# A change to a kernel

A Trainium2 kernel in raw Bass. Each change is traced through the code before it is run; then its result is given, and at the end why.

## The inputs

From the reference program:

~~~python
D_MODEL = 1024
BATCH = 1
SEQ = 256
DEPTH = 2
EPS = 1e-6
M_HEADS = 4
M_DH = D_MODEL // 8
M_W = M_HEADS * M_DH
M_CHUNK = 128
CONV_K = 4
B_HEADS = 8
B_DH = D_MODEL // 16
B_W = B_HEADS * B_DH
MOBA_BLOCK = 256
MOBA_TOPK = 3
MOBA_QCHUNK = 64
C_HEADS = 8
C_DH = D_MODEL // 16
C_VDH = 2 * C_DH
C_W = C_HEADS * C_VDH
C_QBLOCK = 128
PEER_HEADS = 8
PEER_NKEYS = 128
PEER_N = PEER_NKEYS * PEER_NKEYS
PEER_DK = 256
PEER_TOPK = 16
PEER_TOK_CHUNK = 128
IN_EVEN = 4 * M_W + 2 * M_HEADS + 3 * B_W
MIX_EVEN = M_W + B_W
IN_ODD = 4 * C_HEADS * C_DH + C_HEADS * C_VDH
N_EVEN = (DEPTH + 1) // 2
N_ODD = DEPTH // 2
DEPTH_2 = 1
HEAD_DIM = 64
MEM_LEN = 256
GRID_W = 64
NA_HEADS = D_MODEL // (2 * HEAD_DIM)
NA_WIN_ROWS = 8
NA_WIN_COLS = 16
DIL_PAIRS = ((128, 1), (512, 4), (2048, 16))
DIL_GROUPS = len(DIL_PAIRS)
DIL_HEADS_PER_GROUP = D_MODEL // (4 * HEAD_DIM)
DIL_HEADS = DIL_GROUPS * DIL_HEADS_PER_GROUP
DIL_BLOCK = 128
MEM_HEADS = 4
T5_BUCKETS = 32
T5_MAX_DIST = 1024
def setup_inputs(seed=0):
    out = dict(first_inputs(seed))
    for name, value in second_inputs(seed + 1).items():
        if name != "x":
            out[name + "_2"] = value
    return out
def setup_inputs(seed=0):
    import zlib
    import numpy as np
    out = dict(_drawn_inputs(seed))
    spreads = {}
    factors = {'norm_mix_g': 2.987,
     'ev_igate_b': 8.0,
     'ev_mnorm_g': 2.896,
     'ev_qn_g': 3.937,
     'ev_kn_g': 5.23,
     'od_qn_g': 4.071,
     'od_kn_g': 3.066,
     'g_mix_2': 2.908,
     'qk_gain_2': 3.791,
     't5_table_2': 3.173,
     'g_mem_2': 8.0,
     'b_r1_2': 50.44,
     'b_r2_2': 27.112,
     'od_onorm_g': 3.363,
     'na_rpb_2': 5.596,
     'g_ffn_2': 8.0}
    for name, (base, spread) in spreads.items():
        noise = np.random.default_rng([zlib.crc32(name.encode()), seed]).standard_normal(out[name].shape)
        drawn = base * np.exp(spread * noise) if base else spread * noise
        out[name] = jnp.asarray(drawn.astype(out[name].dtype))
    for name, factor in factors.items():
        out[name] = (out[name] * factor).astype(out[name].dtype)
    return out
~~~

## The kernel

This version passes the check below. Parts that the changes do not touch are left out, as marked.

~~~python
import math
from contextlib import ExitStack
import numpy as np
import concourse.bass as bass
from concourse import mybir
F32 = mybir.dt.float32
U32 = mybir.dt.uint32
ALU = mybir.AluOpType
ACT = mybir.ActivationFunctionType
AX = mybir.AxisListType
P = 128
HALF = P // 2
D = 1024
S = 256
T = S // P
KT = D // P
EPS = 1e-6
NEG = -1e30
RING = 4
CH = 512
# ... lines 21 to 27 left out
PEER_H, NKEYS, TOPK = 8, 128, 16
# ... lines 29 to 31 left out
PICKS = 2 * UNITS * TOPK
ROWS = 8
DIAGS = 8
IN1, OUT1, WQ1 = 12, 4, 8
PARTS = IN1 + OUT1 + WQ1
# ... lines 37 to 43 stand in the diff
FULL = CAP
PIECES = 12
C_ID, C_DIST, C_MASKT, C_NAM, C_BLK, C_IOTA = 0, 128, 512, 768, 832, 960
C_SEL = C_IOTA + P
C_N = C_SEL + 1
# ... lines 49 to 60 left out
def shape_constants():
# ... lines 62 to 65 left out
    c[:, C_DIST:C_DIST + 3 * P] = np.where(dist >= 0, dist, -NEG)
# ... lines 67 to 85 left out
    for g, (win, dil) in enumerate(DIL_PAIRS):
        dmask[:, g] = np.where((rel % dil == 0) & (n <= win // 2), 0, NEG)
    return c, onehot, dmask
def weight_stream():
# ... lines 90 to 92 left out
    for n in (2, 3, 0, 1):
        slots.append(("ada", view("ada_w", 0, n * CH), [("part", n), ("quarters", n)]))
    vecs = [("vec", view("ada_w", l, n * CH), [("sum" if l == 0 or n >= 10 else "row", l, n)])
            for l in range(2) for n in range(12) if l or n >= 4]
    for i in MIX_VECS:
        vecs[i] = ("mix", vecs[i][1], [("part", vecs[i][2][0][2]), ("fold", *vecs[i][2][0][1:])])
    def rows(name, w, c0, dst):
# ... lines 100 to 142 left out
def attention_segments(stage, v):
# ... lines 144 to 147 left out
    def unit(chunk, base, parts):
        u = len(units)
        units.append(dict(chunk=chunk, base=base, n=len(parts), first=len(segs)))
        for i, (qt, kt, b, bias, val) in enumerate(parts):
# ... lines 152 to 160 left out
def last_segments(v):
# ... lines 162 to 168 left out
    for h in range(NA_HEADS):
        bias = [na_bias[:, h, (2 - 2 * t) * GRID_W:(2 - 2 * t) * GRID_W + S] for t in range(T)]
        home = (flat_y, flat_h)[h // 4][:, h % 4 * CH:(h % 4 + 1) * CH]
        seg(h, 0, 4, h, bias, (zn, 64 * h), home, 0, [stat[:, 2 * h + t:2 * h + t + 1] for t in range(T)])
    wide = [spare[:, 0:3 * CH], spare[:, 3 * CH:6 * CH], flat_y[:, 0:3 * CH], flat_h[:, 0:3 * CH]]
    for pair in range(2):
        for g in range(DIL_GROUPS):
            for h in (2 * pair, 2 * pair + 1):
# ... lines 177 to 179 left out
                seg(NA_HEADS + h, 8, 14, i, bias, (zn, 512 + 64 * i), wide[h][:, g * CH:(g + 1) * CH], free,
                    [stat[:, 16 + 6 * h + 3 * t + g:17 + 6 * h + 3 * t + g] for t in range(T)], g == 0, g == DIL_GROUPS - 1)
    for h in range(MEM_HEADS):
        home = (flat_y[:, 3 * CH:4 * CH], flat_h[:, 3 * CH:4 * CH], work[:, 0:CH], work[:, CH:2 * CH])[h]
# ... lines 184 to 186 left out
def program(nc, a, out):
    ctx = ExitStack()
    with ctx:
        ctx.enter_context(nc.allow_non_contiguous_dma(reason="small parameter columns"))
        def sb(name, shape, dt=F32):
            return ctx.enter_context(nc.sbuf_tensor(name, shape, dt))
        def sem(name):
            return ctx.enter_context(nc.semaphore(name))
        x = sb("x", [P, T, D])
        h = sb("h", [P, T, D])
        y_g2 = sb("y_g2", [P, 4 * D])
        y = y_g2[:, 0:T * D].rearrange("p (t n) -> p t n", t=T)
        g2 = y_g2[:, T * D:4 * D].rearrange("p (l n) -> p l n", l=2)
        hT = sb("hT", [P, KT, S])
        mod = sb("mod", [P, 5 * D])
        arena = sb("arena", [P, 32768])
        ring = arena[:, 0:RING * KT * CH].rearrange("p (r n) -> p r n", r=RING)
        zbuf = arena[:, 16384:24576]
        tk = arena[:, 24576:30720]
# ... lines 206 to 212 stand in the diff
        convw = cst[:, C_CONV:C_CONV + 32].rearrange("p (c n) -> p c n", c=8)
        gate_w = cst[:, C_GATE:C_GATE + 64].rearrange("p (k c) -> p k c", k=KT)
        gw36 = cst[:, C_ROUTE:C_ROUTE + 288].rearrange("p (k c) -> p k c", k=KT)
        ada_rows = sb("ada_rows", [P, 3, CH])
        small = sb("small", [P, 64])
        nmax = sb("nmax", [P, 8])
        den = sb("den", [P, 8])
        eps = sb("eps", [P, 1])
        ones1 = sb("ones1", [P, 1])
        rbias = cst[:, C_GATE:C_GATE + 36]
        modc = cst[:, C_GATE + 48:C_GATE + 64]
        lam_rows = sb("lam_rows", [P, 4, 64])
        onorm_t = sb("onorm", [P, P])
        onorm = onorm_t[:, :]
        ident = cst[:, C_ID:C_ID + P]
        quarter = cst[:, C_SEL:C_SEL + 1]
        flat_h = h[:, :, :].rearrange("p t n -> p (t n)")
        mix_part = [flat_h[:, CH:2 * CH], flat_h[:, 3 * CH:4 * CH]]
        ada_part = [work[:, 0:CH], work[:, CH:2 * CH]]
        dist = cst[:, C_DIST:C_DIST + 3 * P]
        maskT = cst[:, C_MASKT:C_MASKT + S]
        na_mask = cst[:, C_NAM:C_NAM + GRID_W]
        blk = cst[:, C_BLK:C_BLK + P]
        iota_cap = cst[:, C_IOTA:C_IOTA + CAP]
        iota = cst[:, C_IOTA:C_IOTA + TOPK]
        memv = ada_rows[:, 0, :].rearrange("p (t n) -> p t n", t=T)
        mem_rows = [y[:, 0, :], h[:, 0, :]]
        rowbuf = [arena[:, 2048 * b:2048 * (b + 1)] for b in ROW_HOMES]
        ring1 = [mod[:, 0:2048], tk[:, 4096:6144]]
        ring2 = [work[:, :], ring1[1]]
        zq = zbuf[:, 0:1024].rearrange("p (h n) -> p h n", h=C_HEADS)
        zk = zbuf[:, 1024:3072].rearrange("p (h n) -> p h n", h=C_HEADS)
        zv = zbuf[:, 3072:5120].rearrange("p (t n) -> p t n", t=T)
        zt1 = zbuf[:, 5120:5632].rearrange("p (b c n) -> p b c n", b=2, c=2)
        squares = [work[:, 512 * b:512 * (b + 1)] for b in range(2)]
        soft = [[work[:, 0:512], work[:, 512:1024], h[:, t, 0:512], h[:, t, 512:1024]] for t in range(T)]
        softT = [work[:, 1536:2048], zbuf[:, 5632:6144]]
        root64 = work[:, 1024:1536]
        na_bias = mod[:, 2048:5120].rearrange("p (h j) -> p h j", h=NA_HEADS)
        dil_bias = tk[:, 0:12 * 384].rearrange("p (i j) -> p i j", i=12)
        def zt(c):
            b, c = (zbuf, c) if c < 16 else (mod, c - 16)
            return b[:, c * S:(c + 1) * S]
        def zt2(c):
            b, c = (zbuf, c) if c < 16 else (mod, c - 16)
            return b[:, c * S:(c + 2) * S]
        def chunks(c, n):
            b, c = (zbuf, c) if c < 16 else (mod, c - 16)
            return b[:, c * S:(c + n) * S].rearrange("p (c n) -> p c n", c=n)
        zn = zbuf[:, 4096:4096 + T * 1536].rearrange("p (t n) -> p t n", t=T)
        gp = ctx.enter_context(nc.psum_tensor("gp", [P, 2, 512], F32))
        sp_ = ctx.enter_context(nc.psum_tensor("scores", [P, 2, 512], F32))
# ... lines 265 to 270 left out
        loaded = sem("loaded")
        c_ready = sem("c_ready")
        w_landed = [sem(f"w_landed{i}") for i in range(RING)]
# ... lines 274 to 298 left out
        x_ready = sem("x_ready")
# ... lines 300 to 377 left out
        r_mm = sem("r_mm")
# ... lines 379 to 381 left out
        p_in = [sem(f"p_in{i}") for i in range(AHEAD)]
        p_used = sem("p_used")
        e_up = sem("e_up")
        e_act = sem("e_act")
        e_sig = sem("e_sig")
        e_down = sem("e_down")
# ... lines 388 to 393 stand in the diff
        sel_ready = sem("sel_ready")
        gath_done = sem("gath_done")
        selt_done = sem("selt_done")
        selt_moved = sem("selt_moved")
# ... lines 398 to 407 left out
        for n, (name, _, _) in enumerate(slots):
# ... lines 409 to 412 left out
        place, before, use, taken, held = [], [], [], {}, [0] * RING
        for n, (name, _, _) in enumerate(slots):
            kind = name if name == "ada" else "vec" if name in ("vec", "mix") else "last" if name in ("in2", "out2") else "query" if name == "wq0" else "lead"
            order = turns_of[kind]
            r = order[taken.get(kind, 0) % len(order)]
            taken[kind] = taken.get(kind, 0) + 1
# ... lines 419 to 423 left out
        for m, n in enumerate(phase_slots["in0"]):
# ... lines 425 to 435 left out
        order += [(n, t) for t in range(T) for n in phase_slots["out2"]]
        group_of = {grp: g for g, grp in enumerate(order)}
# ... lines 438 to 492 left out
        def last_bank(i):
            return (sp_ if i < 8 or i // 2 % 2 else gp)[:, i % 2, :]
# ... lines 495 to 497 left out
        def norm_bank(stage_name, b):
            return op[:, 1, :] if stage_name == "moba" else (sp_[:, 0, :], sp_[:, 1, :], op[:, 0, :])[b]
# ... lines 500 to 511 left out
        picks = zbuf[:, 6144:8192]
# ... lines 513 to 534 left out
        EXP_ROWS = [{row + 2: u for row, (u, stage) in rows.items() if stage == 4} for rows in PICK_ROWS]
# ... lines 536 to 543 left out
        ml_rows = tk[0:4, 3072:3072 + 9 * S].rearrange("p (r n) -> p r n", r=9)
        I_, F_, A_, E_, B_, G_, NM_, EM_, ONE_ = (ml_rows[:, i, :] for i in range(9))
        ml_cols = small[:, 0:16].rearrange("p (c t h) -> p c t h", c=2, t=T)
        t5_hot = tk[0:T5_BUCKETS, 5376:5376 + TW]
        t5_mask = flat_y[0:DIL_HPG, 0:3 * TW]
# ... lines 549 to 554 stand in the diff
        route = zbuf[:, 6400:6400 + 256]
        route_u = zbuf[:, 6656:6688].bitcast(U32)
        hot0 = zbuf[:, 6688:6704].rearrange("p (t n) -> p t n", t=T)
        hot1 = zbuf[:, 6704:6720].rearrange("p (t n) -> p t n", t=T)
        picked_in = zbuf[:, 6720:6784].rearrange("p (t n) -> p t n", t=T)
        w_in = zbuf[:, 7064:7128].rearrange("p (t n) -> p t n", t=T)
        picked = zbuf[:, 6800:6864].rearrange("p (t n) -> p t n", t=T)
        rank = zbuf[:, 6864:6928].rearrange("p (t n) -> p t n", t=T)
        w_over = zbuf[:, 6928:6992].rearrange("p (t n) -> p t n", t=T)
        below = zbuf[:, 6992:7056].rearrange("p (t n) -> p t n", t=T)
        over = zbuf[:, 7056:7058]
        flag = zbuf[:, 7058:7059].bitcast(U32)
        all_ones = gvec[:, 0:P]
        earlier = gvec[:, P:2 * P]
        xe = mod[:, 0:1024].rearrange("p (k n) -> p k n", k=KT)
        eout = mod[:, 1024:2048]
        selT = mod[:, 2048:2304].rearrange("p (t n) -> p t n", t=T)
        sel = mod[:, 2304:2560].rearrange("p (t n) -> p t n", t=T)
        selg = mod[:, 2560:2816].rearrange("p (t n) -> p t n", t=T)
        hid = mod[:, 2816:3328].rearrange("p (f n) -> p f n", f=4)
        hid_rows = mod[:, 3328:3840]
# ... lines 576 to 579 left out
        def spill_view(s, j):
            return moe_slot[s].rearrange("p (k c) -> p k c", k=KT if j < 2 else 4)
        def spill_src(j, e):
            v = w_e[j].rearrange("e (k p) n -> p e k n", p=P)
            if isinstance(e, int):
                return v[:, e, :, :]
            return v[:, bass.ds(e, 1), :, :].rearrange("p o k n -> p (o k) n")
        def piece_place(q, n):
            if isinstance(q, int) and q == 0 and n < AHEAD:
                return n
# ... lines 590 to 599 stand in the diff
            return a["moe_pieces"][bass.ds(q, 1), n, :, :].rearrange("o p n -> p (o n)")
# ... lines 601 to 607 stand in the diff
                    slot_free(sync, before[n])
                sync.dma_start(ring[:, place[n], :], a["w_slots"][n]).then_inc(w_landed[place[n]], 16)
            for n in range(phase_slots["in2"][0]):
                load_weights(n)
            sync.wait_ge(h_ready, T)
            sync.wait_ge(y_ready, 1)
            for q in range(q_of(T, 2)):
                if q == WQ1:
                    sync.wait_ge(sub_done, 4 + PEER_H)
                    sync.dma_start(keys, a["peer_keys"][1].rearrange("c n d -> n c d")).then_inc(loaded, 16)
# ... lines 618 to 621 left out
            sync.wait_ge(x_ready, T + 5)
            for t in range(T):
                sync.dma_start(mem_rows[t], a["mem_2"][0][t * P:(t + 1) * P, :]).then_inc(loaded, 16)
# ... lines 625 to 628 left out
            for n in range(phase_slots["in2"][0], phase_slots["in2"][0] + RING):
                sync.wait_ge(vsum, rows_left(place[n]))
                sync.dma_start(ring[:, place[n], :], a["w_slots"][n]).then_inc(w_landed[place[n]], 16)
            for n in range(phase_slots["in2"][0] + RING, len(slots)):
                load_weights(n)
            def first_piece(n):
                sync.dma_start(moe_slot[n], piece_src(0, n)).then_inc(p_in[n], 16)
            def next_piece(q, n):
                r = piece_place(q, n)
                sync.dma_start(moe_slot[r], piece_src(q, n)).then_inc(p_in[r], 16)
            for n in range(2):
# ... lines 640 to 653 stand in the diff
            for n in range(PIECES):
                sync.wait_ge(p_used, PIECES + n - (AHEAD if n < AHEAD - MOE_RING else MOE_RING) + 1)
                next_piece(1, n)
            with sync.Fori(2, QUADS) as q:
                for n in range(PIECES):
                    sync.wait_ge(p_used, q * PIECES + (n - MOE_RING + 1))
                    next_piece(q, n)
            for n in range(4):
                sync.wait_ge(scat_read, 4 * (QUADS - 1) + 2 * n + 2)
# ... lines 663 to 665 left out
            with sync.If(sync.value_load(flag[0:1, 0:1], min_val=0, max_val=2 * S) > 0):
                sync.wait_ge(p_used, PIECES * QUADS)
                for s in range(MOE_RING):
                    e, j = divmod(s, 3)
                    sync.dma_start(spill_view(s, j), spill_src(j, e)).then_inc(p_in[s], 16)
                with sync.Fori(1, N_EXP // 2) as i:
                    for s in range(MOE_RING):
# ... lines 673 to 677 left out
                        sync.dma_start(spill_view(s, j), spill_src(j, i * 2 + e)).then_inc(p_in[s], 16)
                sync.wait_ge(x_ready, 6 * T + 1)
# ... lines 680 to 684 left out
        def _(pool):
# ... lines 686 to 690 left out
            def load_gain(n, src):
                if n >= 1:
                    pool.wait_ge(gvec_used, T * n)
                row = bass.AP(tensor=src.tensor, offset=src.offset, ap=[[0, P], [1, D]])
                pool.dma_start(gvec[:], row).then_inc(gvec_in, 16)
            def gate_and_square():
                pool.wait_ge(sig_done, 1)
                pool.wait_ge(lam_in, 48)
                pool.tensor_tensor(mo_sig, mo_sig, mnorm.unsqueeze(1).to_broadcast([P, T, CH]), ALU.mult).then_inc(sig_done, 1)
                pool.wait_ge(mm_read, M_HEADS)
                for t in range(T):
                    pool.tensor_tensor(h[:, t, 0:CH], y[:, t, 0:CH], y[:, t, 0:CH], ALU.mult).then_inc(hn_sq, 1)
            def divide_causal():
                for j in range(len(causal)):
                    pool.wait_ge(d_inv, j + 1)
                    for t in range(T):
                        rows = causal_logits(j, t)
                        k = 2 * (j % 4) + t
                        ins = pool.tensor_tensor(rows, rows, den[:, k:k + 1].to_broadcast([P, (t + 1) * P]), ALU.mult)
                    ins.then_inc(scale_ready, 1)
            def divide_last():
                for sg in last_segs:
                    u = sg["u"]
                    pool.wait_ge(d_inv, U0 + u + 1)
                    rows = sg["home"].rearrange("p (t n) -> p t n", t=T)
                    inv = den_last[:, 2 * u:2 * u + 2].unsqueeze(2).to_broadcast([P, T, S])
                    pool.tensor_tensor(rows, rows, inv, ALU.mult).then_inc(scale_ready, 1)
# ... lines 718 to 737 left out
            pool.dma_start(lam_rows[:], bass.AP(tensor=a["od_lam"].tensor, offset=0, ap=[[0, P], [64, 4], [1, 64]])).then_inc(lam_in, 16)
# ... lines 739 to 763 left out
            pool.wait_ge(x_ready, 4 * T + 1)
# ... lines 765 to 776 left out
        def _(pe):
            def project(name, part=slice(None), tile=None):
                for n in phase_slots[name][part]:
# ... lines 780 to 783 left out
                    for j, grp in enumerate(groups):
# ... lines 785 to 789 left out
                        bank = gp[:, g % 2, :]
                        if grp[0] == "part":
# ... lines 792 to 796 left out
                        elif grp[0] == "fold":
# ... lines 798 to 801 left out
                            mm = pe.matmul(bank[r:r + 1, :], ident[0:24, 12 * l + m:12 * l + m + 1], ada_b[:, :], start=False, stop=True)
                        elif grp[0] == "quarters":
# ... lines 804 to 806 left out
                            mm = pe.matmul(bank, ident[0:24, m:m + 1].to_broadcast([24, P]), ada_b[:, :], start=False, stop=True)
# ... lines 808 to 815 left out
                        elif grp[0] == "rows":
# ... lines 817 to 831 left out
                                mm = pe.matmul(bank[:, 0:S], hT[:, k, P:S], w[:, k, grp[1]:grp[1] + S],
                                               start=k == 0, stop=k == KT - 1)
                        else:
                            for c in range(2):
                                for k in range(KT):
                                    mm = pe.matmul(bank[:, c * S:(c + 1) * S], w[:, k, grp[1] + c * P:grp[1] + (c + 1) * P],
                                                   hT[:, k, :], start=k == 0, stop=k == KT - 1)
                        mm.then_inc(gemm_done, 1)
            def keep_clock(name, n):
                pe.wait_ge(gemm_moved, last_group[name])
                for _ in range(n):
                    pe.matmul(gp[:, 0, :], ident, cst[:, 0:512], start=True, stop=True)
            turned = [0]
            def turn(src, halves=2):
                for t in range(T):
                    turn_rows(src[:, t, :], halves)
            def turn_rows(rows, halves=2):
                for b in range(halves):
                    n = turned[0]
                    if n >= 2:
                        pe.wait_ge(turn_moved, n - 1)
                    for c in range(4):
                        k = 4 * b + c
                        mm = pe.transpose(tp[:, n % 2, c * P:(c + 1) * P], rows[:, k * P:(k + 1) * P], ident)
# ... lines 856 to 861 left out
            def turn_normed(t, normed):
                for b in range(2):
# ... lines 864 to 866 left out
                    for c in range(4):
                        k = 4 * b + c
                        mm = pe.transpose(tp[:, n % 2, c * P:(c + 1) * P], h[:, t, k * P:(k + 1) * P], ident)
# ... lines 870 to 882 left out
            def head_spread(stage_name, i):
# ... lines 884 to 888 left out
                for half in range(2):
                    r = 32 * j + 16 * half
                    mm = pe.matmul(tp[64 * half:64 * (half + 1), i % 2, :], ident[:, r:r + 1].to_broadcast([P, 64]),
# ... lines 892 to 930 left out
            def last_values(p):
                for i in (2 * p, 2 * p + 1):
# ... lines 933 to 937 left out
                    for c in range(T):
                        rows, c0 = sg["v"]
# ... lines 940 to 1009 left out
            def causal_values(p):
                for j in (2 * p, 2 * p + 1):
# ... lines 1012 to 1014 left out
                    rows, c0 = causal[j]["v"]
# ... lines 1016 to 1077 left out
            def mlstm():
                pe.wait_ge(silu_done, 8)
                pe.wait_ge(gates_c, 1)
                def scores(hh):
# ... lines 1082 to 1088 left out
                    pe.matmul(sp_[:, hh % 2, S:S + P], k[:, P:S], q[:, P:S], start=True, stop=True).then_inc(mm_s, 1)
# ... lines 1090 to 1115 left out
            def turn_keys(l):
                if l == 0:
                    pe.wait_ge(keys_in, 16)
                else:
                    pe.wait_ge(loaded, 16 * (NLOADS + 1))
# ... lines 1121 to 1195 left out
            def part(t, p):
# ... lines 1197 to 1212 left out
            def sum_squares(t, j):
                pe.wait_ge(d_sq, 4 * t + j + 1)
                pe.matmul(sp_[32 * j:32 * (j + 1), 0, :], blk[:, 48:80], squares[j % 2], start=True, stop=True).then_inc(d_sqsum, 1)
# ... lines 1216 to 1342 left out
            pe.wait_ge(loaded, 16 * NLOADS)
# ... lines 1344 to 1376 left out
            for m in range(RING):
# ... lines 1378 to 1390 left out
            keep_clock("wq0", 6)
# ... lines 1392 to 1396 left out
            project("out2", tile=0)
            project("out2", slice(0, 1), tile=1)
            turn_normed(0, 4 * T + 1)
            project("out2", slice(1, 2), tile=1)
            hT_ready()
            route_tile(0)
            turn_normed(1, 5 * T + 1)
            hT_ready()
            route_tile(1).then_inc(r_mm, 1)
# ... lines 1406 to 1412 stand in the diff
                    for b in range(2):
                        if not (isinstance(i, int) and e2 == 0):
                            pe.wait_ge(e_act, i * 4 + (2 * e2 + b - 1))
                        bank = (sp_ if j == 0 else gp)[:, b, :]
# ... lines 1417 to 1422 left out
                pe.wait_ge(p_in[s0 + 2], i * 16 + (loop[s0 + 2] + 16))
                w = moe_slot[s0 + 2].rearrange("p (k c) -> p k c", k=4)
                pe.wait_ge(e_act, i * 4 + (2 * e2 + 2))
                for t in range(T):
                    for n in range(2):
                        if not (isinstance(i, int) and e2 == 0):
# ... lines 1429 to 1431 left out
                            mm = pe.matmul(bank, aT[:, f, t * P:(t + 1) * P], w[:, f, n * 512:(n + 1) * 512],
                                           start=f == 0, stop=f == 3)
                        mm.then_inc(e_down, 1)
            pe.wait_ge(r_done, 1)
            pe.matmul(tp[:, 0, 0:N_EXP], earlier, picked[:, 0, :], start=True, stop=True)
            pe.matmul(tp[:, 0, N_EXP:2 * N_EXP], all_ones, picked[:, 0, :], start=True, stop=False)
            pe.matmul(tp[:, 0, N_EXP:2 * N_EXP], earlier, picked[:, 1, :], start=False, stop=True).then_inc(rank_done, 1)
            keep_clock("out2", 1)
            def first(p):
                return isinstance(p, int) and p == 0
            def gather_pair(p):
                pe.wait_ge(sel_ready, p + 1)
                if not first(p):
                    pe.wait_ge(xe_moved, p + 1)
                for k in range(KT):
# ... lines 1447 to 1452 left out
            def up(p):
# ... lines 1454 to 1458 left out
                for j in range(2):
                    for kk in range(4):
# ... lines 1461 to 1463 left out
                        r = piece_place(p, n)
                        pe.wait_ge(p_in[r], piece_landed(p, n))
                        w = moe_slot[r].rearrange("p (e k c) -> p e k c", e=QUAD, k=2)
                        for k in range(2):
                            for e in range(QUAD):
                                c = slice(e * CAP, (e + 1) * CAP)
                                mm = pe.matmul(gp[c, j, :], xe[:, 2 * kk + k, c], w[:, e, k, :],
                                               start=kk + k == 0, stop=kk == 3 and k == 1, skip_group_check=True)
                        mm.then_inc(p_used, 1)
            def turn_hidden(p):
                pe.wait_ge(up_act, p + 1)
                for f in range(4):
                    mm = pe.transpose(gp[:, 0, f * P:(f + 1) * P], hid_rows[:, f * P:(f + 1) * P], ident)
# ... lines 1477 to 1485 left out
            def scatter_piece(n):
                pe.wait_ge(down_moved, QUADS + n)
                if n == 0:
                    pe.wait_ge(selt_moved, QUADS * 2)
                for t in range(T):
                    if n >= 2:
                        pe.wait_ge(scat_read, 4 * (QUADS - 1) + 2 * (n - 2) + t + 1)
                    pe.matmul(piece_bank(n, t), selT[:, t, :], eout[:, n * S:(n + 1) * S], start=True, stop=True).then_inc(scat_done, 1)
            def turn_sel(p, before):
                pe.wait_ge(sel_ready, p + 1)
                for t in range(T):
                    if before:
                        pe.wait_ge(scat_read, p * 4 - (1 - t))
                    pe.transpose(tp[:, t, 0:P], selg[:, t, :], ident).then_inc(selt_done, 1)
            def down(p):
                pe.wait_ge(hid_moved, p + 1)
                if not first(p):
                    pe.wait_ge(down_moved, p)
# ... lines 1504 to 1514 stand in the diff
                        scatter_piece(b)
            gather_pair(0)
            pe.wait_ge(over_ready, 1)
            pe.matmul(tp[:, 1, 0:1], all_ones, over[:, 0:1], start=True, stop=True).then_inc(over_sum, 1)
# ... lines 1519 to 1524 left out
            with pe.Fori(1, QUADS - 1) as p:
# ... lines 1526 to 1531 left out
            last = QUADS - 1
# ... lines 1533 to 1537 left out
            with pe.If(pe.value_load(flag[0:1, 0:1], min_val=0, max_val=2 * S) > 0):
                pe.wait_ge(scat_read, 4 * QUADS + 4)
                pe.wait_ge(down_moved, QUADS + 3)
# ... lines 1541 to 1546 left out
        def _(act):
# ... lines 1548 to 1552 left out
            def move(name, part=slice(None), tile=None):
                for n in phase_slots[name][part]:
                    for i, grp in enumerate(slots[n][2]):
# ... lines 1556 to 1559 left out
                        bank = gp[:, g % 2, :]
                        if grp[0] == "part":
                            dst = (mix_part if name == "mix" else ada_part)[grp[1] % 2]
                        elif grp[0] == "quarters":
                            dst = mod[:, grp[1] * CH:(grp[1] + 1) * CH]
                        elif grp[0] == "sum":
                            _, l, m = grp
                            dst = mod[:, m * CH:(m + 1) * CH] if m < 10 else g2[:, l, (m - 10) * CH:(m - 9) * CH]
# ... lines 1568 to 1721 left out
            def move_keys(l):
                act.wait_ge(keys_t, l + 1)
                act.activation(keysT, sp_[:, 1, 0:S].rearrange("p (c n) -> p c n", c=2), ACT.Copy).then_inc(keys_m, 1)
# ... lines 1725 to 1732 left out
            def exp_scores(u):
                act.wait_ge(top_ready, u + 1)
                part = gate[:, col(TOPK * u):col(TOPK * u) + TOPK]
                act.activation(part, part, ACT.Exp).then_inc(gate_e, 1)
            weighed = [0]
            def weigh_row(n):
# ... lines 1739 to 1746 left out
                act.activation(diag[:, n % DIAGS, :], ident, ACT.Copy, scale=coef[:, c:c + 1]).then_inc(diag_ready, 1)
# ... lines 1748 to 1758 left out
            def first_layer_rows():
                for s in range(2, 126):
# ... lines 1761 to 1765 left out
                    if s >= 26 and (s - 26) % 4 == 0 and (s - 26) // 4 < 6:
                        i = (s - 26) // 4
                        act.wait_ge(ada_spread, i + 1)
                        act.activation(mod[:, (4 + i) * CH:(5 + i) * CH], gp[:, i % 2, :], ACT.Copy).then_inc(ada_moved, 1)
# ... lines 1770 to 1816 left out
            def head_exp(t, hh):
                nk = (t + 1) * P
                act.wait_ge(a_max, C_HEADS * t + hh + 1)
                for c in range(2):
                    k = 2 * (hh % 4) + c
                    part = soft[t][hh % 4][:, c * S:c * S + nk]
# ... lines 1823 to 1831 left out
            def second_layer(t):
                base = SLOTS * (t + 1)
                for s in range(2, 126):
# ... lines 1835 to 1845 left out
                    if s == 27:
                        act.wait_ge(d_sqsum, 4 * t + 4)
                        act.activation(root64, sp_[:, 0, :], ACT.Sqrt, scale=1.0 / 64, bias=eps[:, 0:1]).then_inc(d_sqroot, 1)
# ... lines 1849 to 1875 left out
            def half_root(n):
                act.wait_ge(sumsq, 4 + 2 * (n - 3 - 2 * T))
                act.wait_ge(d_sumsq, n + 1)
                act.activation(small[:, 21:22], small[:, 47:48], ACT.Sqrt, scale=1.0 / D, bias=small[:, 48:49]).then_inc(d_root, 1)
            def memory_rows():
# ... lines 1881 to 1889 left out
                act.activation(zt2(22), gp[:, 0, :], ACT.Copy).then_inc(d_moved, 1)
                rows_to(THIRD + 41)
                act.wait_ge(d_mm, q_of(T, 2))
                act.activation(memv, gp[:, 1, :].rearrange("p (t n) -> p t n", t=T), ACT.Copy).then_inc(d_moved, 1)
# ... lines 1894 to 1905 left out
            act.wait_ge(loaded, 16 * NLOADS)
# ... lines 1907 to 1980 left out
            def silu(p):
                act.wait_ge(p_used, p * PIECES + 8)
                act.activation(hid_rows, gp[:, 0, :], ACT.Silu).then_inc(up_silu, 1)
            def move_hidden(p):
                act.wait_ge(hid_turned, p + 1)
                act.activation(hid, gp[:, 0, :].rearrange("p (f n) -> p f n", f=4), ACT.Copy).then_inc(hid_moved, 1)
# ... lines 1987 to 1990 left out
            def move_last():
                for n in range(4):
                    act.wait_ge(p_used, PIECES * QUADS - 3 + n)
                    act.activation(eout[:, n * S:(n + 1) * S], sp_[:, n // 2, n % 2 * S:(n % 2 + 1) * S], ACT.Copy).then_inc(down_moved, 1)
            def move_down(p):
                act.wait_ge(p_used, p * PIECES + PIECES)
                act.activation(eout, sp_[:, :, :].rearrange("p b n -> p (b n)"), ACT.Copy).then_inc(down_moved, 1)
# ... lines 1998 to 2021 left out
        def _(v):
# ... lines 2023 to 2027 left out
            def input_norm():
# ... lines 2029 to 2031 left out
                v.tensor_scalar(small[:, 60:62], small[:, 60:62], 1.0 / D, EPS, ALU.mult, ALU.add).then_inc(sumsq, 1)
# ... lines 2033 to 2035 left out
                for t in range(T):
                    v.scalar_tensor_tensor(out=h[:, t, :], in0=x[:, t, :], scalar=small[:, 58 + t:59 + t],
                                           in1=gvec[:], op0=ALU.mult, op1=ALU.mult).then_inc(gvec_used, 1)
# ... lines 2039 to 2196 left out
            def weigh_and_gate():
# ... lines 2198 to 2219 left out
                v.sem_inc(t5_sum, 1)
# ... lines 2221 to 2239 left out
            def mlstm():
# ... lines 2241 to 2257 left out
                def divide(hh):
# ... lines 2259 to 2268 left out
                    v.sem_inc(mm_read, 1)
# ... lines 2270 to 2291 left out
            def memory_scale(t):
# ... lines 2293 to 2296 left out
                for hh in range(M_HEADS):
                    rows = y[:, t, P * hh:P * (hh + 1)]
# ... lines 2299 to 2302 left out
            def first_residual(t):
                v.wait_ge(gemm_moved, group_of[phase_slots["out0"][-1], t] + 1)
                link(v.tensor_tensor(y[:, t, :], y[:, t, :], modrow(2), ALU.mult))
                v.tensor_tensor(x[:, t, :], x[:, t, :], y[:, t, :], ALU.add).then_inc(x_ready, 1)
                v.wait_ge(x_ready, t + 1)
# ... lines 2308 to 2317 left out
            def pick_round(rows, best, where, r):
                part = slice(8 * r, 8 * r + 8)
# ... lines 2320 to 2396 left out
            def retrieved(l, t):
# ... lines 2398 to 2401 left out
                v.sem_inc(sum_read, 1)
                v.tensor_tensor(x[:, t, :], x[:, t, :], y[:, t, :], ALU.add).then_inc(x_ready, 1)
                v.wait_ge(x_ready, (T + 1, T + 3, T + 5, T + 6)[2 * l + t])
# ... lines 2405 to 2419 left out
            def sum_of_squares(t):
                link(v.tensor_tensor_reduce(h[:, t, :], x[:, t, :], x[:, t, :], 1.0, 0.0, ALU.mult, ALU.add, small[:, 20:21]))
                v.tensor_scalar(small[:, 20:21], small[:, 20:21], 1.0 / D, EPS, ALU.mult, ALU.add).then_inc(d_sumsq, 1)
# ... lines 2423 to 2445 left out
            def second_layer(t):
                base = SLOTS * (t + 1)
                for s in range(2, 125):
# ... lines 2449 to 2485 left out
                    if s == 75:
                        v.wait_ge(d_moved, q_of(t, IN1 + OUT1))
                        link(v.tensor_tensor(y[:, t, :], y[:, t, :], modrow(2), ALU.mult))
                        v.tensor_tensor(x[:, t, :], x[:, t, :], y[:, t, :], ALU.add).then_inc(x_ready, 1)
                        v.wait_ge(x_ready, T + 2 * t + 2)
# ... lines 2491 to 2502 left out
            def last_residual(t, b):
# ... lines 2504 to 2506 left out
                v.tensor_tensor(x[:, t, c], x[:, t, c], gp[:, g % 2, :], ALU.add).then_inc(gemm_moved, 1)
                v.wait_ge(gemm_moved, g + 1)
            def first_half_sum(n):
                v.wait_ge(sumsq, n)
                v.tensor_scalar(small[:, 48:49], small[:, 46:47], 1.0 / D, EPS, ALU.mult, ALU.add).then_inc(d_sumsq, 1)
# ... lines 2512 to 2521 left out
            def mix2_norm(t):
# ... lines 2523 to 2528 left out
                v.sem_inc(h_ready, 1)
            def last_retrieved():
# ... lines 2531 to 2533 left out
                for b in range(2):
                    c = slice(b * CH, (b + 1) * CH)
                    v.tensor_tensor(x[:, 1, c], x[:, 1, c], y[:, 1, c], ALU.add).then_inc(x_ready, 1)
                v.wait_ge(x_ready, 4 * T + 1)
            def mix2_norm_halves():
# ... lines 2539 to 2547 left out
                v.sem_inc(h_ready, 1)
            def memory_rows():
# ... lines 2550 to 2552 left out
                for t in range(T):
                    rows_to(THIRD + 14 + 2 * t)
                    v.wait_ge(loaded, 16 * (NLOADS + 3))
                    link(v.tensor_tensor_reduce(squares, mem_rows[t], mem_rows[t], 1.0, 0.0, ALU.mult, ALU.add,
                                                small[:, 60 + t:61 + t]))
                v.tensor_scalar(small[:, 60:62], small[:, 60:62], 1.0 / D, EPS, ALU.mult, ALU.add).then_inc(sumsq, 1)
# ... lines 2559 to 2562 left out
                for t in range(T):
                    rows_to(THIRD + 20 + t)
                    v.scalar_tensor_tensor(out=mem_rows[t], in0=mem_rows[t], scalar=small[:, 58 + t:59 + t],
                                           in1=gvec[:], op0=ALU.mult, op1=ALU.mult).then_inc(gvec_used, 1)
                    v.wait_ge(gvec_used, 3 * T + t + 1)
                    v.sem_inc(h_ready, 1)
# ... lines 2569 to 2574 left out
            v.wait_ge(loaded, 16 * NLOADS)
# ... lines 2576 to 2583 left out
            v.sem_inc(y_ready, 1)
# ... lines 2585 to 2587 left out
            for c in range(2):
                link(v.tensor_tensor_reduce(y[:, 0, 0:64], lam_rows[:, 2 * c, :], lam_rows[:, 2 * c + 1, :], 1.0, 0.0,
                                            ALU.mult, ALU.add, small[:, 40 + c:41 + c]))
            v.sem_inc(lam_s, 1)
# ... lines 2592 to 2617 left out
            v.sem_inc(y_ready, 1)
            for t in range(T):
                last_residual(t, 0)
                last_residual(t, 1)
                v.sem_inc(x_ready, 1)
                last_norm(t)
# ... lines 2624 to 2629 stand in the diff
            gm = route[:, 80:96].rearrange("p (t n) -> p t n", t=T)
            fsel = route[:, 96:112].rearrange("p (t n) -> p t n", t=T)
            fm = route[:, 112:128].rearrange("p (t n) -> p t n", t=T)
            ge = route[:, 128:136].rearrange("p (t n) -> p t n", t=T)
            p1 = route[:, 136:138]
# ... lines 2635 to 2643 left out
            v.wait_ge(r_mm, 1)
# ... lines 2645 to 2682 left out
            quad = [P, T, QUAD, CAP]
            sel_e, selg_e = (q.rearrange("p t (e n) -> p t e n", e=QUAD) for q in (sel, selg))
# ... lines 2685 to 2689 left out
            v.tensor_tensor(sel_e, sel_e, picked[:, :, 0:QUAD].unsqueeze(3).to_broadcast(quad), ALU.mult).then_inc(sel_ready, 1)
# ... lines 2691 to 2717 left out
            def take_up(p):
                v.wait_ge(up_silu, p + 1)
                v.tensor_tensor(hid_rows, hid_rows, gp[:, 1, :], ALU.mult).then_inc(up_act, 1)
# ... lines 2721 to 2725 left out
            def add_last():
                for n in range(4):
                    for t in range(T):
                        v.wait_ge(scat_done, 4 * (QUADS - 1) + 2 * n + t + 1)
# ... lines 2730 to 2748 left out
            def expert(e2, i):
                for b in range(2):
# ... lines 2751 to 2754 left out
                    v.tensor_tensor(aT[:, 2 * b:2 * b + 2, :], uT[:, 2 * b:2 * b + 2, :],
                                    gp[:, b, :].rearrange("p (c n) -> p c n", c=2), ALU.mult).then_inc(e_act, 1)
# ... lines 2757 to 2766 left out
            v.wait_ge(scat_read, 4 * QUADS + 4)
# ... lines 2768 to 2778 left out
            v.sem_inc(x_ready, T)
# ... lines 2780 to 2782 left out
def kernel(**inputs):
# ... lines 2784 to 2795 left out
    cst, hot, dmask = shape_constants()
# ... lines 2797 to 2824 left out
~~~

## The check

Each version is built for the chip and then run in the instruction-level simulator with its race detector on. The run must end, and the outputs must be finite and agree with the reference within bounds. A version can fail by a data race, a semaphore race, a deadlock, NaN or inf, wrong values, a read of memory that it has not written, or a refusal by the build. The simulator fills memory that was never written with NaN and refuses most reads of bytes that still belong to an earlier tile. The race detector takes semaphore waits and drains, with what follows from them, as order. Queue order serves between TensorE's matmuls and transposes, except in the row-tile case below; on another engine it does not order a compute instruction's write after an earlier compute instruction's read, whatever the distance. It also counts as data races, when nothing orders them, two engines on one PSUM bank and 32-partition quadrant, reads included; two matmuls from different row tiles of one tiling mode into one bank and quadrant; and two Pool instructions in which different Q7 cores both read or both write the same 16 partitions, the cores being counted from each operand's start partition. A wait on an engine's compute instruction covers its earlier compute instructions. Most reads of SBUF or PSUM bytes last written under another tensor's name are refused, padding included.

## Change 1, to the kernel above

~~~diff
--- before.py
+++ after.py
@@ -37,7 +37,7 @@
 N_EXP, N_GRP, PER_GRP = 32, 4, 8
 ROW_HOMES = (0, 1, 2, 3, 4, 5, 6, 7)
 MOE_RING = 6
-AHEAD = 8
+AHEAD = 10
 QUAD = 4
 QUADS = N_EXP // QUAD
 CAP = P // QUAD
@@ -206,7 +206,8 @@
         work = arena[:, 30720:32768]
         gvec = sb("gvec", [P, D])
         cst = sb("cst", [P, C_ALL])
-        ada_b = sb("ada_b", [24, CH])
+        ada_b_t = sb("ada_b", [P, CH])
+        ada_b = ada_b_t[0:24, :]
         cact = cst[:, C_COND:C_COND + KT]
         gains = cst[:, C_GAIN:C_GAIN + 10]
         mix1_g = cst[:, C_MIX1:C_MIX1 + KT]
@@ -388,6 +389,7 @@
         e_acc = sem("e_acc")
         out_done = sem("out_done")
         rank_done = sem("rank_done")
+        earlier_ready = sem("earlier_ready")
         over_ready = sem("over_ready")
         over_sum = sem("over_sum")
         flag_ready = sem("flag_ready")
@@ -549,6 +551,15 @@
         t5_tab = flat_y[0:T5_BUCKETS, 3 * CH:3 * CH + 12]
         na_pad = tk[0:NA_HEADS * NDR, 5888:5888 + RW]
         moe_slot = [ring[:, place[len(slots) - RING + i], :] for i in range(RING)] + [zbuf[:, 0:4096], tk[:, 0:4096], arena[:, 28672:32768], y_g2[:, :]]
+        def down_piece(q, n):
+            if isinstance(q, int) and q == 0 and n in BITS:
+                quarters = [b[:, c:c + S] for b in BITS[n] for c in range(0, b.shape[1], S)]
+                return lambda e, f: quarters[4 * e + f]
+            w = moe_slot[piece_place(q, n)].rearrange("p (e f c) -> p e f c", e=QUAD, f=4)
+            return lambda e, f: w[:, e, f, :]
+        BITS = {8: (zbuf[:, 4096:6144], zbuf[:, 7168:8192], mod[:, 3840:4864]),
+                9: (ada_rows[:, :, :].rearrange("p r n -> p (r n)"), gvec[:, 2 * P:D], cst[:, C_DIST:C_DIST + 768], mod[:, 4864:5120],
+                    lam_rows[:, :, :].rearrange("p r n -> p (r n)"), ada_b_t[:, :])}
         aT = zbuf[:, 4096:5120].rearrange("p (c n) -> p c n", c=4)
         uT = zbuf[:, 5120:6144].rearrange("p (c n) -> p c n", c=4)
         w_gate = zbuf[:, 6144:6144 + T * N_EXP].rearrange("p (t n) -> p t n", t=T)
@@ -590,10 +601,8 @@
             return (n + PIECES - AHEAD) % MOE_RING
         def piece_landed(q, n):
             if isinstance(q, int) and q == 0 and n < AHEAD:
-                return 16
-            if piece_place(q, n) < 4:
-                return q * 32 + (32 if n >= AHEAD else 16)
-            return q * 32 + (16 if n >= MOE_RING else 0)
+                return 16 * len(BITS.get(n, (0,)))
+            return q * 32 + 16 * (2 + (n - AHEAD) // MOE_RING)
         def piece_src(q, n):
             if isinstance(q, int):
                 return a["moe_pieces"][q, n]
@@ -601,7 +610,7 @@
         @block.sync
         def _(sync):
             sync.dma_start(cst[:], a["cst"]).then_inc(loaded, 16)
-            sync.dma_start(ada_b[:], a["ada_b"].rearrange("l (n c) -> (l n) c", n=12)).then_inc(loaded, 16)
+            sync.dma_start(ada_b, a["ada_b"].rearrange("l (n c) -> (l n) c", n=12)).then_inc(loaded, 16)
             sync.dma_start(x[:], a["x"][0].rearrange("(t p) n -> p t n", p=P)).then_inc(loaded, 16)
             def load_weights(n):
                 if before[n] is not None:
@@ -640,14 +649,23 @@
                 held = len(slots) - RING + n
                 sync.wait_ge(gemm_done, group_end(held))
                 first_piece(n)
+            def first_bits(n, part):
+                c = 0
+                for i, bit in enumerate(BITS[n]):
+                    if i in part:
+                        sync.dma_start(bit, a["moe_pieces"][0, n][:, c:c + bit.shape[1]]).then_inc(p_in[n], 16)
+                    c += bit.shape[1]
             sync.wait_ge(y_ready, 2)
-            for n in range(RING, MOE_RING + 1):
+            for n in range(RING, MOE_RING + 2):
                 first_piece(n)
+            first_bits(8, (0, 1, 2))
+            first_bits(9, (0, 3, 4, 5))
             sync.wait_ge(gemm_done, g_n)
             for n in range(2, RING):
                 first_piece(n)
-            sync.wait_ge(x_ready, 5 * T + 1)
-            first_piece(MOE_RING + 1)
+            sync.wait_ge(r_mm, 1)
+            sync.wait_ge(earlier_ready, 1)
+            first_bits(9, (1, 2))
             for n in range(AHEAD, PIECES):
                 sync.wait_ge(p_used, n - AHEAD + 1)
                 next_piece(0, n)
@@ -1406,7 +1424,7 @@
             keep_clock("out2", 4)
             def expert(s0, i):
                 e2 = s0 // 3
-                loop = [piece_landed(QUADS - 1, PIECES - 4 + r if r < 4 else r + 2) for r in range(MOE_RING)]
+                loop = [max(piece_landed(QUADS - 1, n) for n in range(PIECES) if piece_place(QUADS - 1, n) == r) for r in range(MOE_RING)]
                 for j in range(2):
                     pe.wait_ge(p_in[s0 + j], i * 16 + (loop[s0 + j] + 16))
                     w = moe_slot[s0 + j].rearrange("p (k c) -> p k c", k=KT)
@@ -1504,11 +1522,11 @@
                 for b in range(4):
                     r = piece_place(p, 8 + b)
                     pe.wait_ge(p_in[r], piece_landed(p, 8 + b))
-                    w = moe_slot[r].rearrange("p (e f c) -> p e f c", e=QUAD, f=4)
+                    w = down_piece(p, 8 + b)
                     for f in range(4):
                         for e in range(QUAD):
                             c = slice(e * CAP, (e + 1) * CAP)
-                            mm = pe.matmul(sp_[c, b // 2, b % 2 * S:(b % 2 + 1) * S], hid[:, f, c], w[:, e, f, :],
+                            mm = pe.matmul(sp_[c, b // 2, b % 2 * S:(b % 2 + 1) * S], hid[:, f, c], w(e, f),
                                            start=f == 0, stop=f == 3, skip_group_check=True)
                     mm.then_inc(p_used, 1)
                     if isinstance(p, int) and p == QUADS - 1:
@@ -2624,6 +2642,7 @@
             link(v.memset(gvec[:, 0:2 * P], 1.0))
             link(v.memset(earlier[:, 0:1], 0.0))
             link(v.tensor_scalar(earlier[:, 1:P], maskT[:, 0:P - 1], 0.0, None, ALU.is_equal))
+            v.sem_inc(earlier_ready, 1)
             v.wait_ge(r_in, 32)
             gl8 = route[:, 0:16].rearrange("p (t n) -> p t n", t=T)
             fine = route[:, 16:80].rearrange("p (t n) -> p t n", t=T)
~~~

### Trace

1. Hunks in order.
   - `AHEAD` goes 8 to 10; this sizes `p_in` and shifts `piece_place`.
   - `ada_b` becomes a 24-row view of a `[P, CH]` tensor.
   - The semaphore `earlier_ready` is new.
   - `BITS` and `down_piece` scatter pieces 8 and 9 of quad 0 over zbuf, mod, ada_rows, gvec, cst, lam_rows and ada_b_t.
   - `piece_landed` is rewritten.
   - The ada_b DMA uses the view.
   - Sync loads slots 4 to 7 after `y_ready` 2, then bits of 8 and 9; the old `x_ready` wait is gone; two bits come after `r_mm` and `earlier_ready`.
   - `expert`'s `loop` becomes a max over landed counts.
   - `down` takes operands from `down_piece`.
   - The vector engine increments `earlier_ready` after building `earlier`.

2. Do the slots still rotate? `piece_place` beyond the first ten is (n + 2) % 6.
   - Quad 0, n=10 goes to slot 0 after `p_used` 1; n=11 goes to slot 1 after 2.
   - Quad 1: n=0 waits 12-10+1=3 for slot 2, and n=3 waits 6 for slot 5. n=4 waits 12+4-6+1=11 for slot 0, whose holder, piece 10, is the eleventh used. n=6 waits 13 for slot 2, held by quad 1's n=0.
   - Quad 2 onwards: n waits 12q+n-5, which is the piece six earlier in the same slot.

   Each wait names the previous holder, so the rotation holds.

3. Do the landed counts agree?
   - Quad 0, n=10: 16*(2+0)=32, slot 0's second load.
   - Quad 1, n=0: 32+16*(2-2)=32, slot 2's second. n=4: 32+16*(2-1)=48, slot 0's third. n=6: 48, slot 2's third. n=10: 64, slot 0's fourth.
   - Quad 7, last: slots 0 and 1 reach 256 (2+14 loads); slots 2 to 5 reach 240 (1+14 loads).

   The max in `loop` picks those same values, so the spill waits of `loop + 16` match the next increments.

4. Do the bits tile a piece? Piece 8: 2048+1024+1024=4096. Piece 9: 1536+768+768+256+256+512=4096. Every width is a multiple of 256, so there are sixteen quarters, and index 4e+f follows the `(e f c)` layout. Waits are 16*3=48 on `p_in[8]` and 16*6=96 on `p_in[9]`; each is the full total of its DMAs, so no partial completion can satisfy it. `moe_slot` has only eight entries, but `down_piece` returns before indexing it with 8 or 9, and `p_in` has ten semaphores.

5. Does `ada_b_t` add space? A 24-row tensor already reserves its bytes on all partitions, so 2 KiB per partition stays 2 KiB. The readers `ada_b[:, :]` with `ident[0:24, ...]` see the same 24 rows. The moving operands are plain float32 SBUF columns of width 256, legal for TensorE.

6. Is y_g2 free at `y_ready` 2? `flat_y` holds attention homes, and the old code held slot 7 until `x_ready` 11. `last_residual` as printed reads x and gp, not y. What the vector engine awaits before that `sem_inc(y_ready, 1)` is in omitted lines. Slot 6 covers `work`, home of the last memory heads, and the passing order already loaded it there; that hints that the earlier homes are done too, without proving it. The same unseen lines decide zbuf[4096:6144] (`zn`) and mod[3840:5120] (`na_bias`). This stays open.

7. gvec[:, 256:1024] is bit 1 of piece 9. `earlier` and `all_ones` live in gvec[:, 0:256], so there is no overlap with them. The gain row's last reader would be in `last_norm`, omitted; the vector queue reaches `earlier_ready` after it and after the three `link` instructions on gvec, each of which it waits for, and a wait on an engine's compute instruction covers its earlier compute instructions. That bit is ordered against the vector engine.

8. cst is bit 2: `cst[:, C_DIST:C_DIST + 768]`, columns 128 to 895. It overlaps dist (128 to 511), maskT (512 to 767), na_mask (768 to 831) and blk's first 64 columns. Who reads these late? The vector engine's `maskT[:, 0:P - 1]` for `earlier` is read inside a `link`, which waits for that instruction before `v.sem_inc(earlier_ready, 1)`, and sync waits for it. That reader is covered.

9. Is there another reader, on TensorE? `keep_clock` issues `pe.matmul(gp[:, 0, :], ident, cst[:, 0:512], start=True, stop=True)`. Its moving operand spans columns 0 to 511, so 128 to 511 lie inside the bytes the DMA rewrites. The printed calls on the PE queue run as follows:
   - `keep_clock("wq0", 6)` is long before.
   - `route_tile(1).then_inc(r_mm, 1)` is the last printed line before the hunk.
   - `keep_clock("out2", 4)` comes next, as that hunk's context line.
   - After the rank matmuls comes `keep_clock("out2", 1)`.

   So five such matmuls follow the instruction that increments `r_mm`.

10. Does anything order those reads before the DMA? Sync runs `sync.wait_ge(r_mm, 1)`, `sync.wait_ge(earlier_ready, 1)`, then `first_bits(9, (1, 2))`. `r_mm` covers TensorE work up to `route_tile(1)` only. `earlier_ready` comes from the vector engine, which sends it before its own `v.wait_ge(r_mm, 1)`, so it says nothing of later PE work. `first_piece(2)` and `(3)` wait on `gemm_done`, an earlier event.

11. Could the reads be ordered after the DMA instead? `keep_clock` waits only `gemm_moved, last_group[name]`, satisfied by the residual adds. The PE's waits on `p_in[9]` come later, in `down(0)`. The second call follows `pe.wait_ge(r_done, 1)`, a vector result of routing that does not depend on this DMA. So neither direction has an edge: the DMA queue writes cst[:, 128:512] while TensorE may be reading it. The product lands in gp and is overwritten by the next `start=True` group, so values would not suffer; but the accesses are still unordered.

12. Other bits: `ada_rows`, `lam_rows`, ada_b_t and mod[4864:5120] load after `y_ready` 2. Their printed readers (`memv` moves, the lam reductions, the ada folds) belong to earlier layers. Nothing printed reads them later before `down(0)`.

13. Weighing: slot rotation, landed counts, layout and spill counts agree. The open question on y_g2 and zn would also be a race if it failed. The cst overwrite against `keep_clock("out2", 4)` and `keep_clock("out2", 1)` is unordered on every schedule, and the race detector should report it whatever the timing. No deadlock or refusal shows in front of it. The forecast is a data race on the cst columns between the sync DMA and the TensorE reads.

Verdict before the run: it fails with a data race (chance of passing: 5 in 100).

### Result

The version failed with a data race.

~~~text
RaceCondition: Single-core race (core 0)
WRITE(cst) without proper synchronization with prior op READ(cst) which is PE instruction #4488, but this WRITE is only synchronized with PE instructions through #4484. The current op is SDMA packets on HWDGE queue of SP (qSPDynamicHW) engines 0,1,2,3,4,5,6,7,8,9,10,11,12,13,14,15 (#143 on engine 0).
Prior Instruction I-8465 :  PE Matmult out=[dt.float32@gp_set:[[1024, 128], [1, 512]]] in=[dt.float32@cst_set:[[1501, 128], [1, 512]], dt.float32@cst_set:[[1501, 128], [1, 128]]] start_tensor_calc=True stop_tensor_calc=True tile_size=(128, 128) tile_position=(0, 0) 
Current Instruction I-320 :  SP DMACopy out=[dt.float32@cst_set+128:[[1501, 128], [1, 768]]] in=[dt.float32@in_moe_pieces_dram_set+4720896:[[4096, 128], [1, 768]]] queue=qSPDynamicHW mode=Copy oob_is_err=True cce_op=AluOpType.bypass single_packet=False ant_dge_precooked=True  update:S[p_in9]+=16
~~~

## Trying a fix

Steps 9 to 11 found this: PE #4488, four past #4484, fits the fourth matmul of `keep_clock("out2", 4)`, reading cst columns 0 to 511 against DMA I-320 on 128 to 895. Moving the shared operand off those columns cures both late calls without delaying the load.

~~~diff
--- before.py
+++ after.py
@@ -858,6 +858,6 @@
             def keep_clock(name, n):
                 pe.wait_ge(gemm_moved, last_group[name])
-                for _ in range(n):
-                    pe.matmul(gp[:, 0, :], ident, cst[:, 0:512], start=True, stop=True)
+                for _ in range(4 * n):
+                    pe.matmul(gp[:, 0, 0:P], ident, ident, start=True, stop=True)
             turned = [0]
             def turn(src, halves=2):
~~~

The idle matmuls now read only columns 0 to 127, which the DMA never writes, and `4 * n` of width 128 stream as many columns as before. The bank is unchanged and its content is discarded. The risk is a second fault hidden behind this one, likely a late reader of cst, gvec or another scattered piece in omitted lines. The earlier bits were already issued without a report, so a pass is likelier than not. Chance of passing: 83 in 100.

The patched version passed the check.

The run confirms that the race is gone and that no second fault fails the check; the patched version was not run on a chip. The patch cures the fault: it removes the conflicting read, adds no wait and gives up no part of the change. The price is more instructions, since every call of `keep_clock`, `keep_clock("wq0", 6)` included, issues four matmuls for each one before. The printed calls show no other place to mend.

## Why change 1 failed

The deciding rule, which the check states and the message bears out: a wait on an engine's compute instruction covers that instruction and the engine's earlier compute instructions, none after it. A matmul whose product is thrown away still reads its operand, so it needs an order against a write of those bytes.

Before the change no piece was loaded into cst, so these reads met no such writer.

On a chip the race is real, but the product goes to `gp[:, 0, :]` and later groups there begin with `start`, so the outputs would likely be unchanged (not run).

The trace in hindsight. The forecast was right, for the right cause; steps 9 to 11 decided it, and they hold.

One detail of step 12 is false: it counts the `memv` moves as readers of `ada_rows`, but the printed `act.activation(memv, gp[:, 1, :]` line writes `memv`, which is a view of `ada_rows`. Recounted: the landed counts (32, 48, 64, 256, 240), the bits' sums of 4096 and the 48 and 96 waits agree with the code.

Step 6 rested on left-out lines, as it said, and step 12 on printed readers only. The patched version keeps those early loads unchanged, so the check finds no race in them. Step 11's remark that values would not suffer fits the code; it was not run.

To carry over. When a load is moved into bytes that already serve another use, list the reads of those bytes on every engine, including warm-up matmuls whose result is thrown away. Check that each read is ordered before the load, by an awaited increment on it or on a later compute instruction in its queue, or through a chain of waits or drains; a read whose value does not matter may instead be ordered after the load.
